# A change to a kernel

A Trainium2 kernel in raw Bass. Each change is traced through the code before it is run; then its result is given, and at the end why.

## The inputs

From the reference program:

~~~python
D_MODEL = 2048
BATCH = 1
SEQ = 256
DEPTH = 1
CHUNK = 64
N_META = 16
Q_BLOCK = 128
EPS = 1e-6
D_SSM = D_MODEL // 2
SSM_GROUP = 16
N_SSM_GROUPS = D_SSM // SSM_GROUP
SSM_STATE = 64
DT_MIN = 1e-3
DT_MAX = 1e-1
MLA_HEADS = 8
QK_NOPE = 128
QK_ROPE = 64
V_HEAD = 128
Q_LORA = 512
KV_LORA = 256
D_ATTN = MLA_HEADS * V_HEAD
ROPE_BASE = 10000.0
D_MIX = D_SSM + D_ATTN
D_IN = D_SSM + Q_LORA + KV_LORA + QK_ROPE
D_FF = 5504
CONV_W = 3
_first_inputs = first_inputs
_narrow_inputs = first_inputs
DEPTH_2 = 2
HEAD_DIM = 128
N_MIXERS = 4
HEADS_PER_MIXER = D_MODEL // HEAD_DIM // N_MIXERS
GROUP_WIDTH = HEADS_PER_MIXER * HEAD_DIM
MIX_WIDTH = N_MIXERS * GROUP_WIDTH
ROPE_THETA = 500000.0
ROPE_FRACTION = 4
NSA_KV_WIDTH = HEAD_DIM
NSA_CMP_BLOCK = 32
NSA_CMP_STRIDE = 16
NSA_CMP_HIDDEN = 256
NSA_SLC_BLOCK = 64
NSA_TOPK = 16
NSA_LOCAL_BLOCKS = 2
NSA_WINDOW = 512
DIFF_QK_DIM = HEAD_DIM // 2
D_FF_2 = 5632
CONV_WIDTH = 3
NEG_INF = -1e30
FORCE_SCORE = 1e9
def setup_inputs(seed=0):
    out = dict(first_inputs(seed))
    for name, value in second_inputs(seed + 1).items():
        if name != "x":
            out[name + "_2"] = value
    return out
def setup_inputs(seed=0):
    import zlib
    import numpy as np
    out = dict(_drawn_inputs(seed))
    spreads = {}
    factors = {'lam_re': 3.229,
     'norm_mix_pre_2': 8.0,
     'norm_mix_post_2': 8.0,
     'norm_mlp_pre_2': 8.0,
     'norm_mlp_post_2': 8.0,
     'nsa_pe_k_2': 8.0,
     'nsa_pe_v_2': 8.0,
     'nsa_cmp_k1_2': 8.0,
     'nsa_cmp_k2_2': 8.0,
     'nsa_cmp_v1_2': 8.0,
     'nsa_cmp_v2_2': 7.11,
     'fox_forget_bias_2': 8.0,
     'diff_lambda_2': 8.0,
     'diff_norm_2': 64.0,
     'mlp_conv_b_2': 28.234}
    for name, (base, spread) in spreads.items():
        noise = np.random.default_rng([zlib.crc32(name.encode()), seed]).standard_normal(out[name].shape)
        drawn = base * np.exp(spread * noise) if base else spread * noise
        out[name] = jnp.asarray(drawn.astype(out[name].dtype))
    for name, factor in factors.items():
        out[name] = (out[name] * factor).astype(out[name].dtype)
    return out
~~~

## The kernel

This version passes the check below. Parts that the changes do not touch are left out, as marked.

~~~python
import math
from contextlib import ExitStack
import concourse.bass as bass
import numpy as np
from concourse import mybir
F32 = mybir.dt.float32
F32R = mybir.dt.float32r
ALU = mybir.AluOpType
ACT = mybir.ActivationFunctionType
P = 128
D = 2048
DC = D // P
# ... lines 13 to 47 left out
def mixer_plan():
# ... lines 49 to 54 left out
    def use(count, *names):
# ... lines 56 to 58 left out
        banks += count
# ... lines 60 to 98 left out
def front_plan():
    uses, banks = {}, 0
    for name, count, each in (("in", 15, 1), ("sums", 1, 1), ("q_b", 1, 4), ("sums", 1, 1), ("q_b", 2, 4), ("k_b", 1, 8), ("rstd_t", 1, 1),
                              ("rope", 1, 5), ("v_b", 1, 6)):
        first = sum(1 for n, _ in uses if n == name)
        for k in range(first, first + count):
# ... lines 105 to 109 left out
def back_plan():
    plan, uses, banks = [], {}, 0
    for kind, count, each in (("glu", TILES1["glu"], 0), ("w_out", TILES1["w_out"], 2)):
        for k in range(count):
# ... lines 114 to 171 left out
class Builder:
# ... lines 173 to 179 left out
    def at(self, name, shape, offset, dtype=F32):
        self.serial += 1
        return self.nc.alloc_sbuf_tensor_at(f"{name}_{self.serial}", shape, dtype, offset=self.base + offset)
# ... lines 183 to 187 left out
R_F = R_XN + 32 * CH
# ... lines 189 to 194 left out
def build(nc, ins, outs, dbg=None, upto=None):
    ctx = ExitStack()
    with ctx:
# ... lines 198 to 212 left out
        A = [ctx.enter_context(nc.psum_tensor(f"att{s}", [P, 512], F32)) for s in range(4)]
        stream = ins["stream"]
        class Phase:
# ... lines 216 to 222 left out
            def sem(self, name):
                s = nc.alloc_semaphore(f"{self.name}_{name}")
# ... lines 225 to 339 left out
        with Phase("front") as ph:
# ... lines 341 to 365 left out
            def _(sp):
# ... lines 367 to 402 left out
            def _(pool):
# ... lines 404 to 478 left out
            def _(pe):
# ... lines 480 to 673 left out
                def scores(u):
# ... lines 675 to 681 left out
                    pe.matmul(A[u % 2][0:nq, 0:nk], qn[:, h, q0:q0 + nq], kn[:, h, 0:nk], start=True, stop=False, skip_group_check=True)
                    pe.matmul(A[u % 2][0:nq, 0:nk], qp[rows, h // 2, q0:q0 + nq], kr[rows, 0:nk], start=False, stop=True,
                              skip_group_check=True).then_inc(scored, 1)
                def turn_p(u):
# ... lines 686 to 693 left out
                    for j, (k0, n, _) in enumerate(key_tiles[i]):
# ... lines 695 to 738 left out
            def _(act):
# ... lines 740 to 905 left out
            def _(dve):
                count = [0]
                def link(m):
                    count[0] += 1
                    m.then_inc(step, 1)
                    dve.wait_ge(step, count[0])
# ... lines 912 to 1196 left out
        fp1 = b.at("f_pair1", [P, 2, DC, T2], R_F, F32R)
# ... lines 1198 to 1214 left out
        with Phase("back") as ph:
# ... lines 1216 to 1227 left out
            def _(sp):
# ... lines 1229 to 1242 left out
            def _(pool):
# ... lines 1244 to 1247 left out
            def _(pe):
# ... lines 1249 to 1252 left out
                def pair_high(use, n, k, pairs, cols):
                    both = bank(use)[:, :].rearrange("p (a t) -> p a t", a=2)
                    pe.matmul(both, whi[:, slot(n), k * P:k * P + P], pairs[:, :, k, cols], start=(k == 0), stop=False, skip_group_check=True)
                def pair_low(use, n, k, nk, pairs, cols):
                    return pe.matmul(bank(use)[:, 0:T2], wlo[:, slot(n), k * P:k * P + P], pairs[:, 0, k, cols], start=False,
                                     stop=(k == nk - 1), skip_group_check=True)
# ... lines 1259 to 1293 left out
                for n in range(NB + 20, N1):
# ... lines 1295 to 1319 left out
                    if c == 0:
                        for i in range(2):
                            pe.wait_ge(w_hi, n + i + 1)
                            pe.wait_ge(bank_free, UB + use + i - 3)
                            for j in range(np_ - 1):
                                if i == 0:
                                    pe.wait_ge(f_low, up_at1[p] + j + 1)
                                pair_high(use + i, n + i, j, fp1, every)
                            pe.wait_ge(w_lo, n + i + 1)
                            for j in range(np_ - 1):
                                pair_low(use + i, n + i, j, np_, fp1, every)
                        pe.wait_ge(f_low, up_at1[p] + np_)
                        for i in range(2):
                            pair_high(use + i, n + i, np_ - 1, fp1, every)
                            pair_low(use + i, n + i, np_ - 1, np_, fp1, every).then_inc(w_used, 1)
                    elif c >= 2:
                        pe.wait_ge(w_hi, n + 1)
                        pe.wait_ge(bank_free, UB + use - 3)
                        for j in range(np_):
                            pair_high(use, n, j, fp1, every)
                        pe.wait_ge(w_lo, n + 1)
                        for j in range(np_):
                            m = pair_low(use, n, j, np_, fp1, every)
                        m.then_inc(w_used, 1)
                    if p == last and c == DC - 1:
                        pe.wait_ge(gathered, DC - 3)
                        pe.matmul(A[0][:, 0:2], cst("ident", P), nought, start=True, stop=False, skip_group_check=True)
                        for h in range(2):
                            pe.matmul(A[0][:, h:h + 1], sq_sum1[:, h * P:h * P + P], cst("ones", 1), start=False, stop=False,
                                      skip_group_check=True)
                        for i in (DC - 2, DC - 1):
                            pe.wait_ge(y_squared, i + 1)
                            for h in range(2):
                                m = pe.matmul(A[0][:, h:h + 1], sq1[:, i % 4, h * P:h * P + P], cst("ones", 1), start=False,
                                              stop=(i == DC - 1), skip_group_check=True)
                            m.then_inc(y_summed, 1)
            @ph.block.scalar
            def _(act):
# ... lines 1358 to 1361 left out
                def root(std, bank_, after, count, dim, little=eps):
                    act.wait_ge(after, count)
# ... lines 1364 to 1369 left out
                def high_f(j):
                    act.wait_ge(hid_done, j + 1)
                    act.activation(fp1[:, 0, j - up_at1[pass_of1(j)], :], hid1[:, j % 2, :], ACT.Copy).then_inc(f_high, 1)
# ... lines 1373 to 1426 left out
            def _(dve):
# ... lines 1428 to 1436 left out
                def invert(std, count):
                    dve.wait_ge(rooted, count)
                    dve.reciprocal(std, std).then_inc(inverted, 1)
                def low_f(j):
                    dve.wait_ge(f_high, j + 1)
                    at = j - up_at1[pass_of1(j)]
                    dve.tensor_tensor(fp1[:, 1, at, :], hid1[:, j % 2, :], fp1[:, 0, at, :].bitcast(F32), ALU.subtract).then_inc(f_low, 1)
# ... lines 1444 to 1539 left out
        fp2 = b.at("f_pair2", [P, 2, DC, T2], R_F, F32R)
        xh2, xl2, fh2, fl2 = xp2[:, 0, :, :], xp2[:, 1, :, :], fp2[:, 0, :, :], fp2[:, 1, :, :]
# ... lines 1542 to 1636 left out
        def layer(l):
# ... lines 1638 to 1645 left out
            rope_in = [q4a[:, c, :] for c in range(4)] + [kvs[:, 0, :], kvs[:, 1, :]]
            rope_to = [qr[:, c, :] for c in range(4)] + [kvs[:, 0, :], kvs[:, 1, :]]
            rope_after = [USE2["a", c] for c in range(4)] + [USE2["a", 6], USE2["a", 7]]
            for c in range(4):
                rope_in += [q4d[:, c, :], k4d[:, c, :]]
                rope_to += [q4d[:, c, :], k4d[:, c, :]]
                rope_after += [USE2["d", c], USE2["d", 4 + c]]
            rope_of = lambda c: ("rot_h", "cos_h", "sin_h") if c < 6 else ("rot_d", "cos_d", "sin_d")
            W1_CHUNKS = (0, 1, 2, 3, 8, 9, 10, 11, 12, 13, 14, 15)
            win = lambda e: slice(e * P, (e + 1) * P)
            n0 = N1 + l * N2
            u0 = U1 + l * USES2
            n_all = N1 + LAYERS * N2
            with Phase(f"layer{l}") as ph:
                (swapped, by_cos, by_sin, added, padded, summed, high, low, gated, fx, fe, fl_, lm, hidden, hidden_t,
                 hidden_hi, hidden_lo, scored, masked, expd, inv, normed, turned, copied, valued, taken_hi, taken, squared,
                 rms_sum, d_rooted, chain, d_high, d_low, part_done, z_scored, z_abs, z_log, z_plus, z_cut, z_masked, z_sum, z_arg,
                 z_weigh, z_value, z_high, z_low, y_squared, y_summed, rooted, inverted, scaled, joined, x_high, x_low,
                 x_squared, x_summed, r_turned, u_copied, u_scaled, ident, conv, acted, hid_done, f_high, f_low, d_half,
                 halved, v_loaded, gathered, spread) = (ph.sem(k) for k in (
                     "swapped", "by_cos", "by_sin", "added", "padded", "summed", "high", "low", "gated", "fx", "fe", "fl", "lm",
                     "hidden", "hidden_t", "hidden_hi", "hidden_lo", "scored", "masked", "expd", "inv", "normed", "turned",
                     "copied", "valued", "taken_hi", "taken", "squared", "rms_sum", "d_rooted", "chain", "d_high", "d_low",
                     "part_done", "z_scored", "z_abs", "z_log", "z_plus", "z_cut", "z_masked", "z_sum", "z_arg", "z_weigh",
                     "z_value", "z_high", "z_low", "y_squared", "y_summed", "rooted", "inverted", "scaled", "joined", "x_high",
                     "x_low", "x_squared", "x_summed", "r_turned", "u_copied", "u_scaled", "ident", "conv", "acted", "hid_done",
                     "f_high", "f_low", "d_half", "halved", "v_loaded", "gathered", "spread"))
                slot = lambda n: (n0 + n) % RAW
                bank = lambda use: G[(u0 + use) % 4]
                wide_of = lambda n: PLAN2[n % N2][2]
                gain = lambda name, c: v2[:, V2[name] + c:V2[name] + c + 1]
                up_at = [sum(PASSES2[:p]) for p in range(len(PASSES2))]
                pass_of = lambda j: max(p for p in range(len(PASSES2)) if up_at[p] <= j)
                F2 = sum(PASSES2)
                @ph.block.sync
                def _(sp):
                    clear_old(sp)
                    for n in range(max(0, b.issued - n0), min(N2 + RAW, n_all - n0)):
                        if n == NM2 + 2 * F2 + 2 * DC + RAW:
                            sp.wait_ge(conv, 4 * F2)
                            sp.dma_start(v2[:, :], ins["vec2"][l + 1]).then_inc(v_loaded, 16)
                        wide = wide_of(n)
                        sp.wait_ge(w_used, n0 + n - (RAW - 1))
                        sp.dma_start(raw[:, slot(n), 0:wide], stream[n0 + n][:, 0:wide]).then_inc(w_loaded[slot(n)], 16)
                    b.issued = min(n0 + N2 + RAW, n_all)
                    sp.wait_ge(v_loaded, 16)
                @ph.block.gpsimd
                def _(pool):
                    def join(e):
                        for c in range(DC):
                            pool.wait_ge(scaled, DC * e + c + 1)
                            pool.tensor_tensor(X(c), X(c), scaled_y[:, c % 4, :], ALU.add).then_inc(joined, 1)
                    join(0)
                    pool.memset(kvc[:, :, T2:T1], 0.0)
                    pool.memset(tbh[:, :, 512:BW].bitcast(F32), 0.0)
                    pool.memset(tbl[:, :, 512:BW].bitcast(F32), 0.0)
                    pool.memset(hidh[:, :, :].bitcast(F32), 0.0)
                    pool.memset(hidl[:, :, :].bitcast(F32), 0.0).then_inc(padded, 1)
                    for c in range(14):
                        pool.wait_ge(bank_free, u0 + rope_after[c] + 1)
                        if c >= 2:
                            pool.wait_ge(added, c - 1)
                        pool.tensor_tensor(rope_a[:, c % 2, :], rope_in[c], cst(rope_of(c)[1], T2), ALU.mult).then_inc(by_cos, 1)
                    join(1)
                @ph.block.tensor
                def _(pe):
                    def sum_y(c, e):
                        pe.wait_ge(y_squared, DC * e + c + 1)
                        if c == 0:
                            pe.matmul(A[0][:, 0:2], cst("ident", P), nought, start=True, stop=False, skip_group_check=True)
                        for i in range(2):
                            m = pe.matmul(A[0][:, i:i + 1], sq[:, c % 4, i * P:i * P + P], cst("ones", 1), start=False, stop=(c == DC - 1),
                                          skip_group_check=True)
                        m.then_inc(y_summed, 1)
                    def sum_x(c, e):
                        pe.wait_ge(x_squared, DC * e + c + 1)
                        pe.matmul(A[1][:, 0:T2], cst("ones", 128), sq_x[:, c % 8, :], start=(c == 0), stop=(c == DC - 1)).then_inc(x_summed, 1)
                    def pair_high(use, n, k, pairs):
                        both = bank(use)[:, :].rearrange("p (a t) -> p a t", a=2)
                        pe.matmul(both, whi[:, slot(n), k * P:k * P + P], pairs[:, :, k, :], start=(k == 0), stop=False, skip_group_check=True)
# ... lines 1726 to 1738 stand in the diff
                            pe.wait_ge(bank_free, u0 + use + i - 3)
                        for c in range(DC):
                            if (e, c) == (0, DC // 2):
                                pe.wait_ge(w_lo, n0 + n + 2)
                            pe.wait_ge(x_low, DC * e + c + 1)
                            for i in range(2):
                                if e == 0:
                                    out, at = bank(use + i)[:, 0:T2], slice(c * P, (c + 1) * P)
                                    pe.matmul(out, whi[:, slot(n + i), at], xh2[:, c, :], start=(c == 0), stop=False)
                                    pe.matmul(out, whi[:, slot(n + i), at], xl2[:, c, :], start=False, stop=False)
                                    m = pe.matmul(out, wlo[:, slot(n + i), at], xh2[:, c, :], start=False, stop=(c == DC - 1))
                                else:
                                    pair_high(use + i, n + i, c, xp2)
                                    m = pair_low(use + i, n + i, c, DC, xp2)
                                if c == DC - 1:
                                    m.then_inc(w_used, 1)
                            if c:
                                sum_x(c - 1, e)
                        sum_x(DC - 1, e)
                    def turn_rstd():
                        pe.wait_ge(inverted, 2)
                        for i in range(2):
                            m = pe.matmul(A[3][:, i:i + 1], rstd_x[0:1, i * P:(i + 1) * P], cst("ones", 1)[0:1], start=True, stop=True)
                        m.then_inc(r_turned, 1)
                    def turn_rope(c):
                        if c < 2:
                            pe.wait_ge(rooted, 2)
                        pe.wait_ge(bank_free, u0 + rope_after[c] + 1)
                        if c >= 2:
                            pe.wait_ge(by_sin, c - 1)
                        pe.matmul(A[c % 2][:, 0:T2], cst(rope_of(c)[0], 128), rope_in[c], start=True, stop=True).then_inc(swapped, 1)
                    def scores(u):
                        x = units[u]
                        if u == first_of[3]:
                            pe.wait_ge(bank_free, u0 + USE2["dv", 0] + 2)
                            pe.wait_ge(added, 14)
                        if u == first_of[0]:
                            pe.wait_ge(bank_free, u0 + USE2["cmp2", 0] + 1)
                        if u == first_of[2]:
                            pe.wait_ge(bank_free, u0 + USE2["cv", 0] + 2)
                            pe.wait_ge(fl_, 1)
                        if u >= 2:
                            pe.wait_ge(masked, u - 1)
                        for j, (left, right, c0) in enumerate(x["scores"]):
                            m = pe.matmul(A[u % 2][:, c0:c0 + right.shape[-1]], left, right, start=(j == 0),
                                          stop=(j == len(x["scores"]) - 1), skip_group_check=True)
                        m.then_inc(scored, 1)
                    def turn(u):
                        x = units[u]
                        pe.wait_ge(normed, u + 1)
                        if u >= 1:
                            pe.wait_ge(copied, u)
                        for j, (k0, kn) in enumerate(x["keys"]):
                            m = pe.transpose(A[2][0:kn, j * P:(j + 1) * P], Pr[:, u % 3, k0:k0 + kn], cst("ident", P))
                        m.then_inc(turned, 1)
                    def value(u):
                        x = units[u]
                        pe.wait_ge(copied, u + 1)
                        if x["first"] and x["group"] >= 1:
                            pe.wait_ge(taken, x["group"])
                        for j, (k0, kn) in enumerate(x["keys"]):
                            m = pe.matmul(A[3][:, 0:P], x["values"][j], PT[0:kn, u % 2, j * P:(j + 1) * P],
                                          start=(x["first"] and j == 0), stop=(x["last"] and j == len(x["keys"]) - 1))
                        m.then_inc(valued, 1)
                    def stick(q):
                        if q < 4:
                            h = q
                            if h == 0:
                                pe.wait_ge(bank_free, u0 + USE2["bv", 0] + 2)
                            if h >= 2:
                                pe.wait_ge(z_masked, h - 1)
                            pe.matmul(A[h % 2][:, 0:256], k4b[:, h, 0:P], q4b[:, h, :], start=True, stop=True)
                            pe.matmul(A[h % 2][:, 256:STICK], k4b[:, h, P:T2], q4b[:, h, P:T2], start=True, stop=True).then_inc(z_scored, 1)
                        if 1 <= q < 5:
                            h = q - 1
                            s = soft[:, h % 2, :]
                            pe.wait_ge(z_cut, h + 1)
                            if h >= 1:
                                pe.wait_ge(z_arg, h)
                            pe.matmul(A[2][:, 0:256], cst("tri_ge", P), s[:, 0:256], start=True, stop=False, skip_group_check=True)
                            pe.matmul(A[2][:, 128:256], cst("ones", P), s[:, 256:STICK], start=False, stop=True, skip_group_check=True)
                            pe.matmul(A[2][:, 256:STICK], cst("tri_ge", P), s[:, 256:STICK], start=True, stop=True).then_inc(z_sum, 1)
                        if 2 <= q < 6:
# ... lines 1822 to 1825 left out
                            pe.matmul(A[3][:, 0:256], v4b[:, 0, h * P:(h + 1) * P], zmask[:, h % 2, 0:256], start=True, stop=False,
                                      skip_group_check=True)
                            pe.matmul(A[3][:, 128:256], v4b[:, 1, h * P:(h + 1) * P], zmask[:, h % 2, 256:STICK], start=False, stop=True,
                                      skip_group_check=True).then_inc(z_value, 1)
# ... lines 1830 to 1862 left out
                    for n, (kind, k, wide, mid, end) in enumerate(PLAN2):
# ... lines 1864 to 1961 left out
                        elif kind == "dn":
                            p, c = divmod(k, DC)
                            np_ = PASSES2[p]
                            if c == 0:
                                for i in range(2):
                                    pe.wait_ge(w_hi, n0 + n + i + 1)
                                    pe.wait_ge(bank_free, u0 + use + i - 3)
                                    for j in range(np_ - 1):
                                        if i == 0:
                                            pe.wait_ge(f_low, up_at[p] + j + 1)
                                        pair_high(use + i, n + i, j, fp2)
                                    pe.wait_ge(w_lo, n0 + n + i + 1)
                                    for j in range(np_ - 1):
                                        pair_low(use + i, n + i, j, np_, fp2)
                                pe.wait_ge(f_low, up_at[p] + np_)
                                for i in range(2):
                                    pair_high(use + i, n + i, np_ - 1, fp2)
                                    pair_low(use + i, n + i, np_ - 1, np_, fp2).then_inc(w_used, 1)
                            elif c >= 2:
                                pe.wait_ge(bank_free, u0 + use - 3)
                                for j in range(np_):
                                    pair_high(use, n, j, fp2)
                                pe.wait_ge(w_lo, n0 + n + 1)
                                for j in range(np_):
                                    m = pair_low(use, n, j, np_, fp2)
                                m.then_inc(w_used, 1)
                            if p == len(PASSES2) - 1 and c == DC - 1:
                                pe.wait_ge(gathered, DC - 3)
                                pe.matmul(A[0][:, 0:2], cst("ident", P), nought, start=True, stop=False, skip_group_check=True)
                                for h in range(2):
                                    pe.matmul(A[0][:, h:h + 1], sq_sum[:, h * P:h * P + P], cst("ones", 1), start=False, stop=False,
                                              skip_group_check=True)
                                for i in (DC - 2, DC - 1):
                                    pe.wait_ge(y_squared, DC + i + 1)
                                    for h in range(2):
                                        m = pe.matmul(A[0][:, h:h + 1], sq[:, i % 4, h * P:h * P + P], cst("ones", 1), start=False,
                                                      stop=(i == DC - 1), skip_group_check=True)
# ... lines 1999 to 2003 left out
                def _(act):
# ... lines 2005 to 2094 left out
                    def root(std, sums, after, count):
                        act.wait_ge(after, count)
# ... lines 2097 to 2182 left out
                def _(dve):
# ... lines 2184 to 2259 left out
                    count = 0
                    for i, x in enumerate(units):
                        if x["last"] and x["mixer"] != 3:
                            count += 1
                            hi_of[i] = count
# ... lines 2265 to 2344 left out
                    def invert(std, count):
                        dve.wait_ge(rooted, count)
# ... lines 2347 to 2509 left out
        with Phase("store") as ph:
# ... lines 2511 to 2516 left out
            def _(act):
                act.activation(root_t, A[0][:, 0:2], ACT.Sqrt, bias=eps[:, 0:1], scale=1.0 / D).then_inc(rooted, 1)
            @ph.block.tensor
            def _(pe):
# ... lines 2521 to 2525 left out
            def _(dve):
# ... lines 2527 to 2541 left out
            def _(pool):
# ... lines 2543 to 2546 left out
            def _(sp):
# ... lines 2548 to 2559 left out
def _cols(w, first, count, width=P, nk=DC):
    rows = [k * P for k in range(nk)]
    return [_pack(w, rows, slice(first + width * c, first + width * (c + 1))) for c in range(count)]
# ... lines 2563 to 2719 left out
~~~

## The check

Each version is built for the chip and then run in the instruction-level simulator with its race detector on. The run must end, and the outputs must be finite and agree with the reference within bounds. A version can fail by a data race, a semaphore race, a deadlock, NaN or inf, wrong values, a read of memory that it has not written, or a refusal by the build. The simulator fills memory that was never written with NaN and refuses most reads of bytes that still belong to an earlier tile.

## Change 1, to the kernel above

~~~diff
--- before.py
+++ after.py
@@ -1726,13 +1726,20 @@
                     def pair_low(use, n, k, nk, pairs):
                         return pe.matmul(bank(use)[:, 0:T2], wlo[:, slot(n), k * P:k * P + P], pairs[:, 0, k, :], start=False,
                                          stop=(k == nk - 1), skip_group_check=True)
+                    def keep_warm(count, pairs):
+                        both = A[3][:, :].rearrange("p (a t) -> p a t", a=2)
+                        for _ in range(count):
+                            pe.matmul(both, pairs[:, 0, 0, 0:P], pairs[:, :, 0, :], start=True, stop=True, skip_group_check=True)
                     def join(e):
                         n = FIRST2[e]
                         use = USE2[PLAN2[n][:2]]
+                        ready = fp1 if (l, e) == (0, 0) else fp2
+                        keep_warm(4, ready)
                         pe.wait_ge(inverted, 2 * e + 1)
                         for i in range(2):
                             m = pe.matmul(A[2][:, i * P:i * P + P], root_t[:, i:i + 1].to_broadcast([P, P]), cst("ident", P), start=True, stop=True)
                         m.then_inc(spread, 1)
+                        keep_warm(11, ready)
                         for i in range(2):
                             if (e, i) != (0, 1):
                                 pe.wait_ge(w_lo, n0 + n + i + 1)
~~~

### Trace

1. The diff, in order.
- New helper `keep_warm(count, pairs)`: `count` PE matmuls into `A[3][:, :]` viewed as `[P, 2, 256]`, stationary `pairs[:, 0, 0, 0:P]`, moving `pairs[:, :, 0, :]`, `start=True, stop=True`, no wait and no increment.
- `ready = fp1` for `(l, e) == (0, 0)`, else `fp2`; `keep_warm(4, ready)` before `pe.wait_ge(inverted, 2 * e + 1)`.
- `keep_warm(11, ready)` after `m.then_inc(spread, 1)`.
No semaphore count changes and no space is added.

2. Operand legality. `A[3]` is `[P, 512]` F32, one bank, and with `a=2` gives t = 256. `pair_high` writes the same view of a bank from `pairs[:, :, k, :]`, so T2 = 256 and the moving operand is 512 columns, within the one-bank limit in the Trainium skill's "PSUM — Partial Sum Buffer". The stationary slice is 128 × 128 F32R in SBUF, the same dtype as the moving one. Shapes and memories fit TensorE.

3. Are the bytes written, under the name read? `fp1` and `fp2` are two tensors at the same offset `R_F`. `high_f(j)` writes `fp1[:, 0, at, :]` and `low_f(j)` writes `fp1[:, 1, at, :]`; `at = 0` opens each pass. At (0, 0) the last writer is the back phase, under `fp1`, and `ready` picks `fp1`. The PE waited on `f_low` there before its `pair_high` reads. At (l ≥ 1, 0) the previous layer's down projection wrote `fp2`, again behind `f_low`. Both close on the name.

4. The remaining case, e = 1. At (0, 1) `ready` is `fp2`, but `FIRST2[1]` is the first tile after the second join, and the `"dn"` branch with its `f_low` waits comes later in `PLAN2`; the gpsimd order `join(0)`, rope, `join(1)` and `y_squared` at `DC + i + 1` fit two sums per layer. The code of `join(e)` must be placed against these. `sum_y(c, e)` counts `DC * e + c + 1`, and the `"dn"` tail waits `y_squared` at `DC + i + 1`, so the down projection's sum is the second in a layer and the output projection's is the first. `join(0)` on gpsimd is first in the phase and waits `scaled` 1..16; `join(1)` waits 17..32 after the rope loop. So `join(0)` adds the previous layer's MLP output, and `join(1)` adds the mixer output, before this layer's MLP. At (0, 1) nothing printed has yet written `fp2` in layer 0: `f_high` and `f_low` advance only in the MLP that follows `join(1)`.

5. What do the bytes at `R_F` hold at (0, 1)? `xh2, xl2, fh2, fl2 = ..., fp2[:, 0, :, :], fp2[:, 1, :, :]` gives `fh2` and `fl2` names beside the pair used by `"dn"`. The semaphores `d_high`, `d_low`, `z_high`, `z_low` and `taken_hi` describe a mixer output split into high and low halves, which the output projection consumes before `join(1)`. The lines that write them are left out. The author separated only (0, 0), which matches a mixer output held in `fp2`. If it sits there, chunk 0 is written under `fp2` and already waited on by PE. The printed lines show neither this nor the opposite, so no stale read follows from them.

6. Later writers of chunk 0. After `join(1)`, `high_f(0)` overwrites `fp2[:, 0, 0, :]` behind `hid_done`, which depends on up-projection matmuls issued after `keep_warm`. The Trainium skill's "TensorE: Matmul & The Clock Gate" states that matmuls start and complete in program order, so an increment on a later matmul covers the warm-up reads. After `join(0)`, any mixer write to `R_F` follows `w_used` from projections issued later on PE. The gpsimd memsets after its `join(0)` wait on `scaled`, which follows `spread`: through `spread` this covers the first 4 matmuls. The offsets of `kvc`, `tbh`, `tbl`, `hidh`, `hidl` are left out.

7. `A[3]` readers. At e = 0 the phase has just begun; the earlier printed sums use `A[0]`, and `turn_rstd` writes `A[3]` only after `inverted` 2, later on PE with `start=True`. At e = 1 the last uses are `value(u)` and `stick`. Their evacuation produces the mixer output, which the output projection waited on before `join(1)`, so those reads finished. `root` reads `A[0]` and the `spread` consumer reads `A[2]`: other banks, no collision.

8. Accumulation. `start=True` clears bits only in `A[3]`; no group is open there during `join`, while `A[1]` and `bank(use + i)` groups begin afterwards. The products are finite and every later group restarts the bank. No wait is added, so no cycle arises.

9. Weighing. No fault is certain on the printed lines. Possible ones are a stale read of `fp2` at (0, 1), then an overlap with the gpsimd memsets. The riskiest new access is `pairs[:, :, 0, :]` under an aliased name, closed for the first join by `ready = fp1 if (l, e) == (0, 0) else fp2`. The version is expected to pass.

Verdict before the run: it passes the check (chance of passing: 62 in 100).

### Result

The version passed the check. It also gave the right result on a Trainium2 chip.

## Why change 1 passed

A near version read memory that it had not written, or went out of bounds:

~~~text
RuntimeError: Attempt to read data for sbuf tensor f_pair2_91_13047 (id: 96) accessed memory that's potentially conflicting with
  - f_pair1_77_4076 (line 182, 
~~~

From that version to this one:

~~~diff
--- before.py
+++ after.py
@@ -1727,17 +1727,18 @@
                         return pe.matmul(bank(use)[:, 0:T2], wlo[:, slot(n), k * P:k * P + P], pairs[:, 0, k, :], start=False,
                                          stop=(k == nk - 1), skip_group_check=True)
-                    def keep_warm(count):
+                    def keep_warm(count, pairs):
                         both = A[3][:, :].rearrange("p (a t) -> p a t", a=2)
                         for _ in range(count):
-                            pe.matmul(both, fp2[:, 0, 0, 0:P], fp2[:, :, 0, :], start=True, stop=True, skip_group_check=True)
+                            pe.matmul(both, pairs[:, 0, 0, 0:P], pairs[:, :, 0, :], start=True, stop=True, skip_group_check=True)
                     def join(e):
                         n = FIRST2[e]
                         use = USE2[PLAN2[n][:2]]
-                        keep_warm(4)
+                        ready = fp1 if (l, e) == (0, 0) else fp2
+                        keep_warm(4, ready)
                         pe.wait_ge(inverted, 2 * e + 1)
                         for i in range(2):
                             m = pe.matmul(A[2][:, i * P:i * P + P], root_t[:, i:i + 1].to_broadcast([P, P]), cst("ident", P), start=True, stop=True)
                         m.then_inc(spread, 1)
-                        keep_warm(11)
+                        keep_warm(11, ready)
                         for i in range(2):
                             if (e, i) != (0, 1):
~~~

The weak place is the operand of the warm-up matmuls. `fp1` and `fp2` are two tensors placed at the same offset `R_F` (`"f_pair1"` and `"f_pair2"`). The simulator refuses a read under one name while the bytes still belong to the other. At `(l, e) == (0, 0)` the last writer of those bytes is the back phase, through `high_f` and `low_f`, under `fp1`.

The near version read `fp2[:, 0, 0, 0:P]` and `fp2[:, :, 0, :]` in every join. Its message names this pair: a read of `f_pair2_91_13047` conflicting with `f_pair1_77_4076`. The message does not name the instruction; it is likely the first `keep_warm(4)` of layer 0. The line `ready = fp1 if (l, e) == (0, 0) else fp2` keeps the passing version right. The rule comes from the message and the two `b.at` lines.

The passing kernel's other printed `fp2` reads, in the `"dn"` branch, stand behind `pe.wait_ge(f_low, ...)`, presumably after writes under that name, though the layer's lines that write `fp2` are left out. No chip run of the near version is shown; both names cover the same bytes and the products are discarded, so harm there is unlikely.

Reuse of chunk 0 is covered because matmuls complete in program order, per the Trainium skill's "TensorE: Matmul & The Clock Gate". `A[3]` is restarted with `start=True` by its next printed users.

The trace in hindsight. Step 3 decided it: it saw `fp1` and `fp2` at one offset `R_F` and matched the last writer's name to `ready` at (0, 0). One detail of step 3 is false: the down projection does not write `fp2`, since the `"dn"` branch only reads it, behind `f_low`, and the writes come before it. The conclusion on the name is not affected.

Step 5 rested on left-out lines and on a guess about the mixer output; step 6 lacked the memset offsets; step 7 inferred the `A[3]` evacuation order from left-out lines. The pass settles these for the checker: at (0, 1) chunk 0 was already written under `fp2`, the 11 later matmuls do not race with the gpsimd memsets, and no `A[3]` reader overlaps. Which lines write `fp2` before `join(1)` is still not printed.

To carry over. When dummy matmuls borrow an existing buffer as operand and two tensors are allocated at the same offset, check for each trip of the loop, the first after a phase change above all, which name last wrote those bytes, and that the read uses that name.
